# A change to a kernel

A Trainium2 kernel in raw Bass. Each change is traced through the code before it is run; then its result is given, and at the end why.

## The inputs

From the reference program:

~~~python
D_MODEL = 1024
BATCH = 1
SEQ = 1024
DEPTH = 1
CHUNK = 64
POOL_WIDTH = 512
POOL_WINDOWS = (2, 4, 8, 16)
POOL_GROUPS = len(POOL_WINDOWS)
POOL_GROUP_DIM = POOL_WIDTH // POOL_GROUPS
HEAD_DIM = 64
N_Q_HEADS = 8
N_KV_HEADS = 2
GQA_GROUP = N_Q_HEADS // N_KV_HEADS
WINDOW = 128
WINDOW_CHUNKS = WINDOW // CHUNK
ROPE_THETA = 500000.0
ROT_DIM = HEAD_DIM // 4
Q_WIDTH = N_Q_HEADS * HEAD_DIM
KV_WIDTH = N_KV_HEADS * HEAD_DIM
IN_WIDTH = POOL_WIDTH + Q_WIDTH + 2 * KV_WIDTH + 2 * D_MODEL
SPLITS = (POOL_WIDTH,
          POOL_WIDTH + Q_WIDTH,
          POOL_WIDTH + Q_WIDTH + KV_WIDTH,
          POOL_WIDTH + Q_WIDTH + 2 * KV_WIDTH,
          POOL_WIDTH + Q_WIDTH + 2 * KV_WIDTH + D_MODEL)
PEER_HEADS = 8
PEER_QDIM = 256
PEER_HALF = PEER_QDIM // 2
N_KEYS = 128
N_EXPERTS = N_KEYS * N_KEYS
PEER_TOPK = 16
PEER_BLOCK = 128
EPS = 1e-6
kernel_name = "chunk_causal_pool_swa_peer_hybrid"
_drawn_inputs = setup_inputs
def setup_inputs(seed: int = 0) -> dict:
    key = jax.random.key(seed)
    ks = jax.random.split(key, 17)
    f32 = jnp.float32
    n = lambda k, shape: jax.random.normal(k, shape, f32)
    return {
        "x": n(ks[0], (BATCH, SEQ, D_MODEL)),
        "g_mix": 1.0 + 0.02 * n(ks[1], (DEPTH, D_MODEL)),
        "w_in": n(ks[2], (DEPTH, D_MODEL, IN_WIDTH)) * D_MODEL ** -0.5,
        "w_pool_grp": n(ks[3], (DEPTH, POOL_GROUPS, POOL_GROUP_DIM, POOL_GROUP_DIM)) * POOL_GROUP_DIM ** -0.5,
        "pool_scale": 1.0 + 0.02 * n(ks[4], (DEPTH, POOL_WIDTH)),
        "attn_sinks": 0.5 * n(ks[5], (DEPTH, N_Q_HEADS)),
        "w_branch_pool": n(ks[6], (DEPTH, POOL_WIDTH, D_MODEL)) * POOL_WIDTH ** -0.5,
        "w_branch_attn": n(ks[7], (DEPTH, Q_WIDTH, D_MODEL)) * Q_WIDTH ** -0.5,
        "w_out": n(ks[8], (DEPTH, D_MODEL, D_MODEL)) * D_MODEL ** -0.5,
        "g_ffn": 1.0 + 0.02 * n(ks[9], (DEPTH, D_MODEL)),
        "w_peer_q": n(ks[10], (DEPTH, D_MODEL, PEER_HEADS * PEER_QDIM)) * D_MODEL ** -0.5,
        "peer_keys_1": n(ks[11], (DEPTH, N_KEYS, PEER_HALF)) * PEER_HALF ** -0.5,
        "peer_keys_2": n(ks[12], (DEPTH, N_KEYS, PEER_HALF)) * PEER_HALF ** -0.5,
        "expert_down": n(ks[13], (DEPTH, N_EXPERTS, D_MODEL)) * D_MODEL ** -0.5,
        "expert_up": n(ks[14], (DEPTH, N_EXPERTS, D_MODEL)) * PEER_HEADS ** -0.5,
        "g_final": 1.0 + 0.02 * n(ks[15], (D_MODEL,)),
    }
def setup_inputs(seed=0):
    import zlib
    import numpy as np
    out = dict(_drawn_inputs(seed))
    spreads = {}
    factors = {'g_mix': 2.83, 'pool_scale': 9.47, 'attn_sinks': 64.0, 'g_final': 23.536, 'g_ffn': 22.391}
    for name, (base, spread) in spreads.items():
        noise = np.random.default_rng([zlib.crc32(name.encode()), seed]).standard_normal(out[name].shape)
        drawn = base * np.exp(spread * noise) if base else spread * noise
        out[name] = __import__('jax').numpy.asarray(drawn.astype(out[name].dtype))
    for name, factor in factors.items():
        out[name] = (out[name] * factor).astype(out[name].dtype)
    return out
~~~

## The kernel

This version passes the check below. Parts that the changes do not touch are left out, as marked.

~~~python
from contextlib import ExitStack
import concourse.bass as bass
from concourse import mybir
import numpy as np
P = 128
D = 1024
KD = D // P
T = 1024
TG = 512
NG = T // TG
TT = TG // P
NBLK = T // P
# ... lines 13 to 17 left out
CH = 64
PH = 8
NK = 128
NPAIR = NK // 2
TOPK = 16
NSEL = PH * TOPK
EPS = 1e-6
DB = 3
ND = NBLK - DB
DT = ND * P
LEAD = (TT - DB) * P
DENSE = [*range(TT, NBLK), *range(DB, TT)]
SPLIT = ((0, 2), (2, ND))
# ... lines 31 to 33 left out
NBANK = 8
# ... lines 35 to 37 left out
U32 = mybir.dt.uint32
# ... lines 39 to 48 left out
C_IDENT = 0
C_PERM = C_IDENT + P
C_IOTA = C_PERM + P
NCONST = C_IOTA + P
# ... lines 53 to 58 left out
PRE = list(range(4, NPAIR, 10))
NPRE = 2 * len(PRE)
# ... lines 61 to 65 left out
FIRST_LATE = min(LATE.values())
# ... lines 67 to 110 left out
def bank_before():
    last, before = {}, {}
    for job, n in BANK_OF.items():
        before[job] = last.get(n)
        last[n] = job
    return before
BEFORE = bank_before()
NORMS = [(g, n) for g in range(NG) for n in range(2)]
ROOTS = {norm: ((0,), (1,), (2,), (3,)) for norm in NORMS}
ROOTS[0, 0] = ((0, 1), (2, 3))
ROOTS[1, 0] = ((0, 1, 2, 3),)
SCALES = {norm: ("dve", "dve", "act", "both") for norm in NORMS}
SCALES[0, 0] = ("dve", "pool", "act", "dve")
SCALES[1, 0] = ("act", "act", "act", "act")
def roots_until(g, n, t):
    before = sum(len(ROOTS[norm]) for norm in NORMS[:NORMS.index((g, n))])
    return before + [t in of for of in ROOTS[g, n]].index(True) + 1
def scales_until(engine, g, n, t):
    of = [who for norm in NORMS[:NORMS.index((g, n))] for who in SCALES[norm]] + list(SCALES[g, n][:t + 1])
# ... lines 130 to 132 left out
def mixer(nc, io, scr):
    with ExitStack() as ctx:
        room = (nc.sbuf_base + 31) // 32 * 32
        taken = [0]
        def place(name, shape, dt=F32, at=None):
            size = 4
            for n in shape[1:]:
                size *= n
            if at is None:
                at = taken[0]
                taken[0] += (size + 31) // 32 * 32
            return nc.alloc_sbuf_tensor_at(f"m_{name}", shape, dt, offset=room + at)
        def here():
            return taken[0]
        def sem(name):
            return ctx.enter_context(nc.semaphore(name))
        banks = [ctx.enter_context(nc.psum_tensor(f"bank{i}", [P, 512], F32)) for i in range(NBANK)]
        at_h = here()
        h = place("h", [P, ND, D])
        hlo = place("hlo", [P, ND, D], F32R, at_h)
        hT = place("hT", [P, KD, ND, P], F32R)
        end_h = room + here()
        const = place("const", [P, NCONST])
        sel_all = place("sel", [P, 2, ND, NSEL])
        gate_all = place("gate", [P, ND, NSEL])
        at_cols = here()
        end_choice = room + here()
        sel, gate = sel_all[:, :, 0:TT], gate_all[:, 0:TT]
# ... lines 161 to 182 left out
        zr = place("zr", [P, 2, TG])
        rot = place("rot", [P, 2, TG])
        yalo = place("yalo", [P, 4, TG], F32R, at_zr)
        at_q = here()
        q4 = place("q4", [P, 4, TG])
        mhi_of = [place("mhi0", [P, KD // 2, TG], F32R, at_q), place("mhi1", [P, KD // 2, TG], F32R, at_pT)]
# ... lines 189 to 194 stand in the diff
        vT_end = place("vT_end", [P, CH])
        v = place("v", [P, 2, TT, P], F32, at_h + 4 * TT * D)
        at_pr = here()
        pr = [place(f"pr{i}", [P, NH, P]) for i in range(2)]
        at_prT = here()
        prT = place("prT", [P, NH, P])
# ... lines 201 to 211 left out
        itop = place("itop", [P, 2, TT, TOPK], U32)
# ... lines 213 to 215 left out
        ctop_kept = place("ctop", [P, TT, TOPK], U32)
        cij = place("cij", [P, 2, TT, TOPK], U32)
        cijf_kept = place("cijf", [P, 2, TT, TOPK])
        spot = place("spot", [P, 2, TT, TOPK])
        gsm = place("gsm", [P, TT, PH])
        eidx = place("eidx", [P, TT, NSEL], I32)
        assert room + taken[0] <= nc.sbuf_usable_end, room + taken[0] - nc.sbuf_usable_end
        s12 = [place(f"s12_{i}", [P, 2, 2, TT, P], F32, at) for i, at in enumerate((at_pooled, at_yaT, at_sg, at_prT))]
        hits = [place(f"hits{i}", [P, TT * TOPK, TOPK], F32, at) for i, at in enumerate((at_sums, at_pr))]
        vlate = [place(f"vlate{i}", [P, TT, 2, TOPK], F32, at_gffn + 512 * i) for i in range(4)]
        ilate = [place(f"ilate{i}", [P, 2, TT, TOPK], U32, at_gffn + 2048 + 512 * i) for i in range(4)]
        hits_late = [hits[0], place("hits_late", [P, TT * TOPK, TOPK], F32, at_rope)]
        ident = const[:, C_IDENT:C_IDENT + P]
        temps = banks[TEMPS]
        first_now = temps[:, 0:TT * TOPK].rearrange("p (t k) -> p t k", t=TT)
        ctop_now = temps[:, 64:64 + TT * TOPK].bitcast(U32).rearrange("p (t k) -> p t k", t=TT)
        itop_now = temps[:, 128:128 + 2 * TT * TOPK].bitcast(U32).rearrange("p (i t k) -> p i t k", i=2, t=TT)
# ... lines 233 to 276 left out
        topk_done = sem("topk_done")
        hit_ready = sem("hit_ready")
        chosen = sem("chosen")
# ... lines 280 to 282 left out
        lead_in, lead_high, lead_low = sem("lead_in"), sem("lead_high"), sem("lead_low")
        pre_done, pre_kept = sem("pre_done"), sem("pre_kept")
        pre_out = [sem(f"pre_out{i}") for i in range(2)]
        last_chosen = sem("last_chosen")
        sel_turned, sel_kept = sem("sel_turned"), sem("sel_kept")
# ... lines 288 to 312 left out
        for m in range(KD):
            for i, name in enumerate(("gp", "ga")):
                frees[name, m] = (sig_ready, 2 * m + 1 + i, 2 * KD) if m > 1 else (early_kept, 2 * m + 1 + i, TT)
            frees["bp", m] = frees["ba", m] = (merged, m + 1, KD)
        for n in range(2 * PH):
            frees["pq", n] = (qd_ready, n + 1, 2 * PH)
# ... lines 319 to 324 stand in the diff
            return pr[t % 2][:, 4 * kv:4 * kv + 4]
        def scaled_place(g, n, t):
            return junk[t][:] if (g, n) == (1, 0) else h[:, t]
        def wait_scaled(eng, g, n, t):
            for engine, done in h_by.items():
# ... lines 330 to 332 left out
        def part_scaled(engine, g, n, t):
            who = SCALES[g, n][t]
            if who != "both":
                return slice(0, D)
            return slice(0, D // 2) if engine == "act" else slice(D // 2, D)
# ... lines 338 to 341 left out
        def wait_used(eng, n):
            g, i = divmod(n, NTILE)
            tile = TILES[i]
            if g == NG:
# ... lines 346 to 352 left out
        def _(sp):
# ... lines 354 to 356 left out
            def load_tile(n):
# ... lines 358 to 360 left out
                src = io["tiles"][i] if g < NG else io["downT"][2 * PRE[i // 2] + i % 2]
                sp.dma_start(raw[:, n % RING], src).then_inc(tile_in[n % RING], 16)
            load_x(0)
            for dst, src in ((const, io["const"]), (vecs, io["vecs"])):
                sp.dma_start(dst[:], src).then_inc(consts_in, 16)
# ... lines 366 to 369 left out
            for dst, src in ((wgrp, io["wgrp"]), (keys, io["keys"]), (gffn, io["gffn"])):
                sp.dma_start(dst[:], src).then_inc(late_in, 16)
            for g in range(NG):
                for i in range(NTILE):
# ... lines 374 to 383 left out
                    if i == TILE["pq", 6] and g + 1 == NG:
# ... lines 385 to 388 left out
                        sp.dma_start(x[:, 0], scr["h2T"]).then_inc(lead_in, 16)
                        sp.wait_ge(choice_out, 64)
                        sp.dma_start(sel_all[:, 0, TT], scr["sel1"][DB]).then_inc(lead_in, 16)
                        sp.dma_start(sel_all[:, 1, TT], scr["sel2"][DB]).then_inc(lead_in, 16)
                        sp.dma_start(gate_all[:, TT], scr["gate"][DB]).then_inc(lead_in, 16)
# ... lines 394 to 402 left out
            for i in range(NPRE):
                if NG * NTILE + RING + i < LAST:
                    load_tile(NG * NTILE + RING + i)
                sp.wait_ge(pre_kept, i + 1)
# ... lines 407 to 410 left out
            sp.wait_ge(lead_in, 64)
            for i in range(2):
                sp.wait_ge(pre_out[i], 8 * NPRE)
        @block.tensor
        def _(pe):
            pe.sem_inc(job_full, NJ)
            pe.wait_ge(consts_in, 16 * 2)
            for g in range(NG):
                def begin(*job):
                    before = BEFORE[job]
# ... lines 421 to 425 left out
                    if BANK_OF[job] == TEMPS and job[0] == "xo":
                        pe.wait_ge(pr_ready, (g + 1) * 2 * TT)
                        if g:
                            pe.wait_ge(hit_ready, 2 * g * PH)
# ... lines 430 to 513 left out
                for t in range(TT):
# ... lines 515 to 527 left out
                    for c in range(2):
                        of = slice(c * CH, (c + 1) * CH)
# ... lines 530 to 549 left out
                def out_term(k, t, n):
                    out = begin("xo", t, n) if k == 0 else bank("xo", t, n)
                    ts, ds = slice(t * P, (t + 1) * P), slice(n * 512, (n + 1) * 512)
# ... lines 553 to 562 left out
                for of, ks in (((0, 1), range(SPLIT_OUT, KD - 1)), ((0, 1), (KD - 1,)), ((2,), range(SPLIT_OUT, KD))):
                    weights("out", ks[-1])
                    for t in of:
# ... lines 566 to 578 left out
                def against_keys(n):
                    out = begin("ss", n)
                    pe.wait_ge(qd_ready, g * 2 * PH + n + 1)
                    for t in range(TT):
                        ins = nc.tensor.matmul(out[:, t * P:(t + 1) * P], qd[:, n % 4, t * P:(t + 1) * P],
                                               keys[:, n % 2], start=True, stop=True)
                    ins.then_inc(job_full, 1)
                project(("pq", 0), ("pq", 0), half=1)
                for n in range(2 * PH):
                    if n + 1 < 2 * PH:
                        project(("pq", n + 1), ("pq", n + 1))
# ... lines 590 to 595 stand in the diff
                pe.wait_ge(w_low, n + 1)
# ... lines 597 to 621 stand in the diff
            def tile_high(to):
                while made[0] < min(to, LAST):
                    n = made[0]
                    act.wait_ge(tile_in[n % RING], 16 * (n // RING + 1))
                    if n >= RING:
                        wait_used(act, n - RING)
                    nc.scalar.activation(whi[:, n % RING], raw[:, n % RING], ACT.Copy).then_inc(w_high, 1)
# ... lines 629 to 631 left out
            def root(g, n, of):
                act.wait_ge(var_ready, roots_until(g, n, of[0]))
                at = slice(of[0], of[-1] + 1)
                nc.scalar.activation(std[:, at], var[:, at], ACT.Sqrt).then_inc(std_ready, 1)
            def scaled(g, n, t):
                act.wait_ge(rinv_ready, roots_until(g, n, t))
                ds = part_scaled("act", g, n, t)
                nc.scalar.activation(scaled_place(g, n, t)[:, ds], x[:, t, ds], ACT.Copy,
                                     scale=rinv[:, t:t + 1]).then_inc(h_by["act"], 1)
            def sqrt_soon(of):
                nc.scalar.activation(small[:, 20:21], of, ACT.Sqrt, scale=0.0)
            def turned(g, n, ks=range(KD)):
                for k in ks:
# ... lines 645 to 647 left out
                    nc.scalar.activation(hT[:, k, 0:TT], by_tile(bank(*job)[:]), ACT.Copy, scale=gain).then_inc(hT_ready, 1)
                    if n and g == 0:
                        nc.scalar.activation(h32[:, k], bank(*job)[:, TG - LEAD:], ACT.Copy, scale=gain).then_inc(h32_ready, 1)
            def keep_raw(g, i, *job):
# ... lines 652 to 654 left out
                nc.scalar.activation(zr[:, i % 2], bank(*job)[:], ACT.Copy).then_inc(raw_ready, 1)
            def gates_exp(g):
                act.wait_ge(garg_ready, g + 1)
                nc.scalar.activation(gate[:], gate[:], ACT.Exp).then_inc(gexp_ready, 1)
# ... lines 659 to 672 left out
            nc.scalar.activation(mask[:], mask_in_f32[:], ACT.Copy).then_inc(mask_ready, 1)
            act.wait_ge(zeroed, 1)
            for g in range(NG):
# ... lines 676 to 678 left out
                for j in range(NPOOL):
# ... lines 680 to 682 left out
                    nc.scalar.activation(pT[:, j, PAD:], bank("p", j)[:], ACT.Copy).then_inc(p_ready, 1)
# ... lines 684 to 689 left out
                nc.scalar.activation(vT[:, 0:CH], vT_end[:], ACT.Copy).then_inc(vT_begun, 1)
                nc.scalar.activation(vT[:, CH:], bank("v")[:], ACT.Copy)
                act.wait_ge(vT_begun, g + 1)
                nc.scalar.activation(vT_end[:], bank("v")[:, TG - CH:], ACT.Copy).then_inc(vT_kept, 1)
                after("v")
                for j in range(4):
                    keep_raw(g, 1 + j, "q", j)
                    after("q", j)
                    if j == 0:
                        for c in range(2):
                            wait_job(act, g, "vT", c)
                            nc.scalar.activation(v[:, c].rearrange("p t c -> p (t c)"), bank("vT", c)[:], ACT.Copy).then_inc(v_ready, 1)
                def expon(t):
# ... lines 703 to 706 left out
                    if t == 0 and g:
                        act.wait_ge(chosen, FIRST_LATE)
# ... lines 709 to 711 left out
                    for hd in range(NH):
                        src = bank("sc", t, hd // 4)[:, hd % 4 * P:(hd % 4 + 1) * P]
                        nc.scalar.activation(pr_of(t, hd // 4)[:, hd % 4], src, ACT.Exp, bias=negm[:, hd:hd + 1], scale=HD ** -0.5,
                                             accum_out=rs[t % 2][:, hd:hd + 1]).then_inc(exp_ready, 1)
                def keep_early(t):
                    wait_job(act, g, *EARLY[t])
                    nc.scalar.activation(sg[:, t // 2, t % 2], bank(*EARLY[t])[:], ACT.Copy).then_inc(early_kept, 1)
# ... lines 719 to 723 left out
                for t in range(TT):
# ... lines 725 to 728 left out
                    nc.scalar.activation(yaT[:, :, t * P:(t + 1) * P],
                                         bank("pv", t)[:].rearrange("p (j c) -> p j c", j=4), ACT.Copy).then_inc(yaT_ready, 1)
# ... lines 731 to 734 left out
                def merge_high(m):
# ... lines 736 to 740 left out
                    nc.scalar.activation(mhi(m), sg[:, m % 2, 0], ACT.Copy).then_inc(m_high, 1)
                for m in range(KD):
                    for i, n in enumerate(("gp", "ga")):
                        src = sg[:, m, i] if m < 2 else bank(n, m)[:]
# ... lines 745 to 749 left out
                        nc.scalar.activation(sg[:, m % 2, i], src, ACT.Sigmoid).then_inc(sig_ready, 1)
# ... lines 751 to 773 left out
                def keep_q(n):
# ... lines 775 to 777 left out
                    nc.scalar.activation(qd[:, n % 4], bank("pq", n)[:], ACT.Copy).then_inc(qd_ready, 1)
                    after("pq", n)
                more = g + 1 < NG
                keep_q(0)
                for n in range(2 * PH):
                    if n + 1 < 2 * PH:
# ... lines 784 to 787 left out
                    nc.scalar.activation(s12[n // 4][:, n // 2 % 2, n % 2].rearrange("p t c -> p (t c)"), bank("ss", n)[:],
                                         ACT.Copy).then_inc(ss_ready, 1)
# ... lines 790 to 797 left out
                        for t in {12: (0, 1), 13: (2, 3)}.get(n, ()):
                            scaled(g + 1, 0, t)
                    if not more and n == 7:
                        act.wait_ge(lead_in, 64)
                        nc.scalar.activation(hT[:, :, TT], x[:, 0].rearrange("p (k n) -> p k n", k=KD),
# ... lines 803 to 810 stand in the diff
                    act.wait_ge(pre_out[i % 2], 16 * (i // 2))
                for half, (a, b) in enumerate(SPLIT):
# ... lines 813 to 823 stand in the diff
            def link(ins):
                own[0] += 1
                ins.then_inc(pool_own, 1)
                pool.wait_ge(pool_own, own[0])
            def tile_low(to):
                while made[0] < min(to, LAST):
                    n = made[0]
                    pool.wait_ge(w_high, n + 1)
                    nc.gpsimd.tensor_tensor(wlo[:, n % RING], raw[:, n % RING], whi[:, n % RING].bitcast(F32),
                                            ALU.subtract).then_inc(w_low, 1)
                    made[0] += 1
            def pool_mean(g, j):
                pool.wait_ge(p_ready, g * NPOOL + j + 1)
                src, lo = pT[:, j], 0
                for i in range(j + 1):
                    lo += 1 << i
                    dst = sums[:, i % 2]
                    link(nc.gpsimd.tensor_tensor(dst[:, lo:], src[:, lo:], src[:, lo - (1 << i):PAD + TG - (1 << i)], ALU.add))
                    src = dst
                head = src[:, PAD:2 * PAD]
                link(nc.gpsimd.tensor_tensor(head, head, rope[:, R_CNT + j * PAD:R_CNT + (j + 1) * PAD], ALU.mult))
                link(nc.gpsimd.tensor_scalar(src[:, PAD:], src[:, PAD:], 1.0 / (2 << j), None, ALU.mult))
                nc.gpsimd.tensor_tensor(pooled[:, j], src[:, PAD:], pT[:, j, PAD:], ALU.subtract).then_inc(pooled_ready, 1)
                pool.wait_ge(pooled_ready, g * NPOOL + j + 1)
            def choose(g, hd, i, between=None):
                cols = slice(hd * TOPK, (hd + 1) * TOPK)
                of = hits if g + 1 == NG or hd < FIRST_LATE else hits_late
                if (g, hd) == (NG - 1, PH - 1):
                    return
                pool.wait_ge(hit_ready, g * 2 * PH + 2 * hd + i + 1)
                hit = of[i][:].rearrange("p (t k) j -> p t k j", t=TT)
                link(nc.gpsimd.tensor_tensor(hit, hit, itopf[:, i].unsqueeze(2)
# ... lines 856 to 858 left out
                for n in (8, 4, 2, 1):
                    dst = hit[:, :, :, 0:n] if n > 1 else sel[:, i, :, cols].unsqueeze(3)
# ... lines 861 to 863 left out
                if g + 1 == NG:
                    pool.sem_inc(chosen, 1)
# ... lines 866 to 869 left out
                nc.gpsimd.tensor_copy(eidx[:, :, cols], scaled).then_inc(chosen, 1)
                pool.wait_ge(chosen, g * PH + hd + 1)
            def keep_choice(g):
                pool.wait_ge(topk_done, g + 1)
                of = slice(g * TT, (g + 1) * TT)
                for name, src in (("sel1", sel[:, 0]), ("sel2", sel[:, 1]), ("eidx", eidx[:]), ("gate", gate[:])):
                    if name != "eidx" or g + 1 < NG:
                        pool.dma_start(scr[name][of].rearrange("t p n -> p t n"), src).then_inc(choice_out, 16)
# ... lines 878 to 882 left out
            for g in range(NG):
# ... lines 884 to 920 left out
                if g + 1 == NG:
                    for hd in range(PH):
                        choose(g, hd, 0)
                        tile_low(made[0] + 1)
                        if hd == 2:
                            pool.wait_ge(lead_high, 1)
                            nc.gpsimd.tensor_tensor(*(v.rearrange("p (k n) -> p k n", k=KD) for v in (hlo[:, TT], x[:, 0])),
                                                    hT[:, :, TT].bitcast(F32), ALU.subtract).then_inc(lead_low, 1)
# ... lines 929 to 942 left out
        def _(dve):
            own = [0]
            def link(ins):
                own[0] += 1
                ins.then_inc(dve_own, 1)
                dve.wait_ge(dve_own, own[0])
# ... lines 949 to 953 left out
            def norm_start(g, n, of):
                dve.wait_ge(ssq_ready, roots_until(g, n, of[0]))
                at = slice(of[0], of[-1] + 1)
                nc.vector.tensor_scalar(var[:, at], ssq[:, at], 1.0 / D, EPS, ALU.mult, ALU.add).then_inc(var_ready, 1)
            def norm_end(g, n, of):
                dve.wait_ge(std_ready, roots_until(g, n, of[0]))
# ... lines 960 to 969 left out
            def turned_low(g, n, k):
# ... lines 971 to 975 left out
                nc.vector.scalar_tensor_tensor(out=hlo[:, 0:TT, k * P:(k + 1) * P], in0=by_tile(bank(*job)[:]), scalar=gain,
                                               in1=hT[:, k, 0:TT].bitcast(F32), op0=ALU.mult, op1=ALU.subtract).then_inc(hT_low, 1)
# ... lines 978 to 997 left out
            def top_pairs(g, hd, values, places, to, low_parts=None, firsts=None):
# ... lines 999 to 1004 left out
                cols = slice(hd * TOPK, (hd + 1) * TOPK)
# ... lines 1006 to 1037 left out
                iota = const[:, C_IOTA:C_IOTA + TOPK]
# ... lines 1039 to 1043 left out
            def last_choice(i):
                hit = hits[i][:].rearrange("p (t k) j -> p t k j", t=TT)
                dve.wait_ge(hit_ready, (NG * PH - 1) * 2 + i + 1)
                link(nc.vector.tensor_tensor(hit, hit, itopf[:, i].unsqueeze(2).to_broadcast([P, TT, TOPK, TOPK]), ALU.mult))
                nc.vector.tensor_reduce(sel[:, i, :, (PH - 1) * TOPK:], hit, AX.X, ALU.add).then_inc(last_chosen, 1)
            def gates_start():
                by_head = gate[:].rearrange("p t (h k) -> p t h k", h=PH)
                link(nc.vector.tensor_copy(gsm[:], by_head[:, :, :, 0]))
                nc.vector.tensor_tensor(by_head, by_head, gsm[:].unsqueeze(3).to_broadcast([P, TT, PH, TOPK]),
                                        ALU.subtract).then_inc(garg_ready, 1)
            def gates_end(g):
# ... lines 1055 to 1058 left out
                nc.vector.tensor_tensor(by_head, by_head, gsm[:].unsqueeze(3).to_broadcast([P, TT, PH, TOPK]),
                                        ALU.mult).then_inc(topk_done, 1)
                dve.wait_ge(topk_done, g + 1)
# ... lines 1062 to 1070 left out
            for g in range(NG):
# ... lines 1072 to 1077 left out
                for i in range(5):
# ... lines 1079 to 1083 left out
                    nc.vector.tensor_tensor(to, rot[:, 0], rot[:, 1], ALU.add).then_inc(roped, 1)
                    dve.wait_ge(roped, g * 5 + i + 1)
                sink = vecs[:, V_SINK:V_SINK + NH]
                def maxima(t):
# ... lines 1088 to 1096 left out
                    nc.vector.tensor_tensor(sarg, sink, mx, ALU.subtract).then_inc(m_ready, 1)
                    dve.wait_ge(m_ready, g * TT + t + 1)
                def ya_low(t):
                    dve.wait_ge(yaT_ready, g * TT + t + 1)
                    ts = slice(t * P, (t + 1) * P)
                    nc.vector.tensor_tensor(yalo[:, :, ts], bank("pv", t)[:].rearrange("p (j c) -> p j c", j=4),
                                            yaT[:, :, ts].bitcast(F32), ALU.subtract).then_inc(yaT_low, 1)
                def shares(t):
                    dve.wait_ge(exp_ready, g * 9 * TT + 9 * t + 1)
                    link(nc.vector.tensor_copy(es_now, es[t % 2]))
                    for kv in range(2):
                        of = slice(4 * kv, 4 * kv + 4)
# ... lines 1109 to 1117 left out
                for t in range(TT):
# ... lines 1119 to 1125 left out
                    nc.vector.scalar_tensor_tensor(out=yplo[:, t], in0=bank("grp", t)[:],
                                                   scalar=vecs[:, V_PSCALE + t:V_PSCALE + t + 1],
                                                   in1=ypT[:, t].bitcast(F32), op0=ALU.mult, op1=ALU.subtract).then_inc(yp_low, 1)
# ... lines 1129 to 1131 left out
                def merge_low(m):
                    dve.wait_ge(m_high, g * KD + m + 1)
                    nc.vector.tensor_tensor(mlo[:, m], sg[:, m % 2, 0], mhi(m).bitcast(F32), ALU.subtract).then_inc(m_low, 1)
                for m in range(KD):
# ... lines 1136 to 1140 left out
                    nc.vector.tensor_tensor(sg[:, m % 2, 0], sg[:, m % 2, 0], sg[:, m % 2, 1], ALU.add).then_inc(merged, 1)
# ... lines 1142 to 1162 left out
                def add_mixed(t):
                    for n in range(2):
                        wait_job(dve, g, "xo", t, n)
                        part = x[:, t, n * 512:(n + 1) * 512]
                        nc.vector.tensor_tensor(part, part, bank("xo", t, n)[:], ALU.add).then_inc(x2_ready, 1)
# ... lines 1168 to 1192 left out
                for hd in range(PH):
# ... lines 1194 to 1196 left out
                        top_keys(g, hd, vlate[hd - FIRST_LATE], ilate[hd - FIRST_LATE])
                    else:
                        last = more and hd == FIRST_LATE - 1
                        firsts, places = (None, itop) if last else (first_now, itop_now)
                        top_keys(g, hd, vtop, places, firsts)
                        if more and hd == 2:
# ... lines 1203 to 1213 stand in the diff
SOON = 8
# ... lines 1215 to 1220 stand in the diff
def of_vector(u):
    return (u + 1) // QV
# ... lines 1223 to 1250 stand in the diff
        quad_done, quad_kept = sem("quad_done"), sem("quad_kept")
        block = ctx.enter_context(nc.Block())
        @block.sync
        def _(sp):
            late["first_loads"](sp)
            for c in range(NTC):
                sp.wait_ge(quad_kept, QUADS * (c + 1))
                dst = scr["table"][:, :, c].rearrange("q p n -> p q n")
                src = out[:, c % 2].rearrange("p q e t -> p q (e t)")
                if c == NTC - 1:
                    sp.dma_start(dst[:, 0:SOON], src[:, 0:SOON]).then_inc(first_out, 16)
                    dst, src = dst[:, SOON:], src[:, SOON:]
                sp.dma_start(dst, src).then_inc(chunk_out[c % 2], 16)
        @block.tensor
        def _(pe):
            for u in range(NQUAD):
# ... lines 1267 to 1271 left out
                if u >= ROH:
                    pe.wait_ge(quad_kept, u - ROH + 1)
                for t in range(4):
                    ins = nc.tensor.matmul(banks[u % ROH][:, t * P:(t + 1) * P], hot[:, u % ROH, 1, t],
                                           hot[:, u % ROH, 0, t], start=True, stop=True)
# ... lines 1277 to 1283 stand in the diff
                    act.wait_ge(chunk_out[c % 2], 16 * (c // 2))
                if u + SPLIT_AHEAD == NQUAD:
                    act.wait_ge(late["tdown_in"][0], 16)
                    nc.scalar.activation(late["tdown_hi"][:, 0], late["tdown"][:, 0], ACT.Copy).then_inc(late["down_high"], 1)
                act.wait_ge(quad_done, u + 1)
                nc.scalar.activation(out[:, c % 2].rearrange("p q e t -> p (q e) t")[:, :, t:t + 4],
                                     banks[u % ROH][:].rearrange("p (t i) -> p i t", t=4), ACT.Copy).then_inc(quad_kept, 1)
        @block.vector
        def _(dve):
            split = [0]
            def link(ins):
# ... lines 1295 to 1312 stand in the diff
                    dve.wait_ge(first_by_pool, of_pool(QG * (s - 1) - 1))
                    dve.wait_ge(first_by_vector, of_vector(QG * (s - 1) - 1))
                link(nc.vector.tensor_tensor(low_raw, iota[:, 0:LOWS].unsqueeze(1).to_broadcast([P, TQ, LOWS]),
                                             digits[:, 1, ts].unsqueeze(2).to_broadcast([P, TQ, LOWS]), ALU.is_equal))
                nc.vector.tensor_tensor(low_hot[:, s % 2], low_raw, cols[:, 1, ts].unsqueeze(2).to_broadcast([P, TQ, LOWS]),
                                        ALU.mult).then_inc(low_ready, 1)
                nc.vector.tensor_tensor(turns(high_hot[:, s % 2])[:, :, 0:TV - 4], highs.to_broadcast([P, QG // QV, TV - 4, HIGHS]),
# ... lines 1320 to 1332 stand in the diff
                    dve.wait_ge(quad_done, u - ROH + 1)
                of = cols[:, 2, 4 * u:4 * u + 4]
                nc.vector.tensor_tensor(hot[:, u % ROH, 1], iota.unsqueeze(1).to_broadcast([P, 4, P]),
                                        of.unsqueeze(2).to_broadcast([P, 4, P]), ALU.is_equal).then_inc(second_ready, 1)
                if by_vector(u):
                    dve.wait_ge(low_ready, s + 1)
                    dve.wait_ge(high_ready, 2 * s + 2)
                    nc.vector.tensor_tensor(hot[:, u % ROH, 0].rearrange("p t (a b) -> p t a b", b=LOWS),
                                            thigh[:, s % 2, u % QG // QV].unsqueeze(3).to_broadcast([P, 4, HIGHS, LOWS]),
                                            low_hot[:, s % 2, t:t + 4].unsqueeze(2).to_broadcast([P, 4, HIGHS, LOWS]),
                                            ALU.mult).then_inc(first_by_vector, 1)
        @block.gpsimd
        def _(pool):
            for u in range(NQUAD):
                s, t = u // QG, u % QG * 4
# ... lines 1348 to 1351 left out
                if u >= ROH:
                    pool.wait_ge(quad_done, u - ROH + 1)
                nc.gpsimd.tensor_tensor(hot[:, u % ROH, 0].rearrange("p t (a b) -> p t a b", b=LOWS),
                                        low_hot[:, s % 2, t:t + 4].unsqueeze(2).to_broadcast([P, 4, HIGHS, LOWS]),
                                        high_hot[:, s % 2, t:t + 4].unsqueeze(3).to_broadcast([P, 4, HIGHS, LOWS]),
                                        ALU.mult).then_inc(first_by_pool, 1)
            pool.wait_ge(first_by_pool, of_pool(NQUAD - 1))
            pool.wait_ge(late["down_high"], 1)
            nc.gpsimd.tensor_tensor(late["tdown_lo"][:, 0], late["tdown"][:, 0], late["tdown_hi"][:, 0].bitcast(F32),
                                    ALU.subtract).then_inc(late["down_low"], 1)
RU = 8
# ... lines 1363 to 1377 left out
def places_of_experts(nc, io, scr, kept, ctx):
    taken = [kept["end_h"]]
    def sb(name, shape, dt=F32):
        at = taken[0]
        size = 4
# ... lines 1383 to 1386 left out
        return nc.alloc_sbuf_tensor_at(name, shape, dt, offset=at)
    def sem(name):
        return ctx.enter_context(nc.semaphore(name))
    late = {}
# ... lines 1391 to 1395 left out
        late[name] = [sb(f"{name}0", shape, dt)]
# ... lines 1397 to 1408 left out
        late[name] = sb(f"e_{name}", shape, dt)
# ... lines 1410 to 1414 left out
    def first_loads(sp):
# ... lines 1416 to 1420 left out
        sp.dma_start(late["gate"][:], scr["gate"][0:DB].rearrange("t p n -> p t n")).then_inc(late["gate_in"], 16)
# ... lines 1422 to 1429 left out
def halves(p, q, half=1):
    return 2 * (2 * p + q) + half + 1
def experts(nc, io, scr, kept, late):
# ... lines 1433 to 1439 left out
    with ExitStack() as ctx:
        def sem(name):
            return ctx.enter_context(nc.semaphore(name))
# ... lines 1443 to 1630 left out
        def _(act):
# ... lines 1632 to 1645 left out
            def expert_gelu(p, q, half):
                cols = slice(SPLIT[half][0] * P, SPLIT[half][1] * P)
                src, dst = down_out(half), weight_place(p, q, half)
                if p in PRE:
# ... lines 1650 to 1652 left out
                    src = w[:, q, cols]
# ... lines 1654 to 1656 left out
            def weights_high(p, q, half):
                cols = slice(SPLIT[half][0] * P, SPLIT[half][1] * P)
# ... lines 1659 to 1734 left out
        def _(dve):
            link_count = [0]
            def link(ins):
                link_count[0] += 1
                ins.then_inc(norm_own, 1)
                dve.wait_ge(norm_own, link_count[0])
            def row(n):
                kind, b, k = ROWS[n]
                dve.wait_ge(up_in[n % RU], 16 * (n // RU + 1))
                src = up[:, n % RU]
# ... lines 1745 to 1757 left out
                else:
                    dve.wait_ge(row_used, n)
                    ins = nc.vector.scalar_tensor_tensor(out=acc[:], in0=src, scalar=act_of[:, b, k:k + 1], in1=acc[:],
# ... lines 1761 to 1809 left out
            def weights_rest(p, q, half):
                cols = slice(SPLIT[half][0] * P, SPLIT[half][1] * P)
# ... lines 1812 to 1884 left out
def build(nc, io):
    scr = {n: nc.dram_tensor(f"all_{n}", shape, dt, kind="Internal").ap() for n, shape, dt in (
# ... lines 1887 to 1889 left out
    kept = mixer(nc, io, scr)
    with ExitStack() as ctx:
        late = places_of_experts(nc, io, scr, kept, ctx)
# ... lines 1893 to 1908 left out
    rot, half = HD // 4, HD // 8
# ... lines 1910 to 1945 left out
def kernel(**inputs):
# ... lines 1947 to 1950 left out
    io = {n: nc.dram_tensor(f"in_{n}", a.shape, F32, kind="ExternalInput").ap() for n, a in arrays.items()}
    io["out"] = nc.dram_tensor("out", (NBLK, P, D), F32, kind="ExternalOutput").ap()
# ... lines 1953 to 1955 left out
~~~

## The check

Each version is built for the chip and then run in the instruction-level simulator with its race detector on. The run must end, and the outputs must be finite and agree with the reference within bounds. A version can fail by a data race, a semaphore race, a deadlock, NaN or inf, wrong values, a read of memory that it has not written, or a refusal by the build. The simulator fills memory that was never written with NaN and refuses most reads of bytes that still belong to an earlier tile.

## Change 1, to the kernel above

~~~diff
--- before.py
+++ after.py
@@ -189,6 +189,7 @@
         junk = [place(f"junk{i}", [P, D], F32, at) for i, at in enumerate((at_q, at_q + 4 * D, at_zr, at_zr + 4 * D))]
         carry = place("carry", [P, NPOOL, PAD])
         cols = place("cols", [P, 3, DT], F32, at_cols)
+        digits = place("digits", [P, 2, DT], F32, at_cols + 4 * 3 * DT)
         pre = place("pre", [P, 2, DT], F32, at_q)
         kT = place("kT", [P, CH + TG])
         vT = place("vT", [P, CH + TG], F32, at_q + 4 * (3 * TG - CH))
@@ -319,6 +320,8 @@
             frees["ss", n] = (ss_ready, n + 1, 2 * PH)
         def bank(*job):
             return banks[BANK_OF[job]]
+        def turned_to(of):
+            return ((banks[0], banks[1]), (banks[6], banks[1][:, P:]), (banks[2], banks[3]))[of]
         def temps_used(g):
             return 2 * (g * PH + (FIRST_LATE - 1 if g + 1 < NG else PH))
         def pr_of(t, kv):
@@ -590,6 +593,11 @@
                     against_keys(n)
                 pe.wait_ge(ss_ready, g * 2 * PH + 2 * PH)
                 pe.wait_ge(qd_ready, g * 2 * PH + 2 * PH)
+            def turn_cols(of, src):
+                for t in range(ND):
+                    ins = nc.tensor.transpose(turned_to(of)[t // 4][:, t % 4 * P:(t % 4 + 1) * P], src[:, t], ident)
+                    if t in (3, ND - 1):
+                        ins.then_inc(sel_turned, 1)
             pe.wait_ge(lead_low, 1)
             for i in range(NPRE):
                 n = NG * NTILE + i
@@ -597,25 +605,24 @@
                 if i >= PRE_BANKS // 2:
                     pe.wait_ge(pre_kept, i - PRE_BANKS // 2 + 1)
                 for half, (a, b) in enumerate(SPLIT):
+                    if half and i == NPRE - 1:
+                        pe.wait_ge(lead_in, 64)
+                        pe.wait_ge(pre_kept, NPRE - 2)
+                        pe.wait_ge(chosen, NG * PH - 1)
+                        pe.wait_ge(last_chosen, 1)
+                        turn_cols(0, sel_all[:, 0])
                     out = banks[2 * i % PRE_BANKS + half][:, 0:(b - a) * P].rearrange("p (t c) -> p t c", c=P)
                     for k in range(KD):
                         at = slice(k * P, (k + 1) * P)
                         ins = term(out, whi[:, n % RING, at], wlo[:, n % RING, at], hT[:, k, a:b], hlo[:, a:b, at],
                                    k == 0, k == KD - 1)
                 ins.then_inc(pre_done, 1)
-            pe.wait_ge(lead_in, 64)
-            pe.wait_ge(pre_kept, NPRE)
-            pe.wait_ge(chosen, NG * PH - 1)
-            pe.wait_ge(last_chosen, 1)
-            for n in range(3 * ND):
-                if n == ND:
-                    pe.wait_ge(topk_done, NG)
-                if n == 2 * ND:
-                    pe.wait_ge(last_chosen, 2)
-                src = (sel_all[:, 0], gate_all[:], sel_all[:, 1])[n // ND][:, n % ND]
-                ins = nc.tensor.transpose(banks[n // 4][:, n % 4 * P:(n % 4 + 1) * P], src, ident)
-                if n % 4 == 3 or n + 1 == 3 * ND:
-                    ins.then_inc(sel_turned, 1)
+            pe.wait_ge(pre_kept, NPRE - 1)
+            pe.wait_ge(last_chosen, 2)
+            turn_cols(2, sel_all[:, 1])
+            pe.wait_ge(sel_kept, 2)
+            pe.wait_ge(topk_done, NG)
+            turn_cols(1, gate_all[:])
         @block.scalar
         def _(act):
             made = [0]
@@ -803,8 +810,14 @@
                                              ACT.Copy).then_inc(lead_high, 1)
                 if more:
                     turned(g + 1, 0)
+            def keep_cols(of, before):
+                for i, size in enumerate((4 * P, DT - 4 * P)):
+                    act.wait_ge(sel_turned, before + i + 1)
+                    nc.scalar.activation(cols[:, of, i * 4 * P:i * 4 * P + size], turned_to(of)[i][:, 0:size],
+                                         ACT.Copy).then_inc(sel_kept, 1)
             for i in range(NPRE):
                 if i == NPRE - 1:
+                    keep_cols(0, 0)
                     gates_exp(NG - 1)
                 act.wait_ge(pre_done, i + 1)
                 if i >= 2:
@@ -813,11 +826,10 @@
                     ins = nc.scalar.activation(pre[:, i % 2, a * P:b * P], banks[2 * i % PRE_BANKS + half][:, 0:(b - a) * P], ACT.Copy)
                 ins.then_inc(pre_kept, 1)
                 tile_high(NG * NTILE + i + RING + 1)
-            flat = cols[:].rearrange("p i n -> p (i n)")
-            for n in range(0, 3 * DT, 512):
-                act.wait_ge(sel_turned, n // 512 + 1)
-                size = min(512, 3 * DT - n)
-                nc.scalar.activation(flat[:, n:n + size], banks[n // 512][:, 0:size], ACT.Copy).then_inc(sel_kept, 1)
+            keep_cols(2, 2)
+            act.wait_ge(pre_kept, NPRE)
+            nc.scalar.activation(banks[ROH][:, 0:P], const[:, C_IOTA:C_IOTA + P], ACT.Copy)
+            keep_cols(1, 4)
         @block.gpsimd
         def _(pool):
             own, made = [0], [0]
@@ -1203,11 +1215,15 @@
                             dve.wait_ge(h2_ready, DB)
                             norm_end(g + 1, 0, range(TT))
                         top_pairs(g, hd, vtop, places, hits, g + 1 if last else None, firsts)
+            last_choice(0)
             gates_start()
-            last_choice(0)
+            last_choice(1)
             gates_end(NG - 1)
-            last_choice(1)
-    return {"const": const, "cols": cols, "at_hot": end_choice + 4 * 3 * DT, "gate": gate_all, "hT": hT, "hlo": hlo, "end_h": end_h, "end_choice": end_choice}
+            dve.wait_ge(sel_kept, 2)
+            link(nc.vector.tensor_scalar(digits[:, 1], cols[:, 0], 0.5 - LOWS / 2, TO_LOWS, ALU.add, ALU.add))
+            link(nc.vector.tensor_scalar(digits[:, 0], digits[:, 1], TO_LOWS, None, ALU.subtract))
+            nc.vector.tensor_tensor(digits[:, 1], cols[:, 0], digits[:, 0], ALU.subtract)
+    return {"const": const, "cols": cols, "digits": digits, "iota": banks[ROH][:, 0:P], "at_hot": end_choice + 4 * 5 * DT, "gate": gate_all, "hT": hT, "hlo": hlo, "end_h": end_h, "end_choice": end_choice}
 TC = 64
 NTC = DT // TC
 QUADS = TC // 4
@@ -1215,6 +1231,8 @@
 SPLIT_AHEAD = 16
 HIGHS, LOWS = 16, 8
 QG, QV = 10, 5
+ROH = 4
+TO_LOWS = LOWS * 1.5 * 2.0 ** 23
 TQ, TV = 4 * QG, 4 * QV
 def by_vector(u):
     return u % QV == QV - 1
@@ -1223,28 +1241,23 @@
 def of_pool(u):
     return u + 1 - of_vector(u)
 def gate_table(nc, io, scr, kept, late):
-    ROH = 4
     NQUAD = NTC * QUADS
-    const, cols = kept["const"], kept["cols"]
+    cols, digits = kept["cols"], kept["digits"]
     chunk_out, first_out = late["chunk_out"], late["first_out"]
     with ExitStack() as ctx:
         def sem(name):
             return ctx.enter_context(nc.semaphore(name))
         hot = nc.alloc_sbuf_tensor_at("hot", [P, ROH, 2, 4, P], F32, offset=kept["at_hot"])
-        at_digits = kept["at_hot"] + ROH * 2 * 4 * P * 4
-        digits = nc.alloc_sbuf_tensor_at("digits", [P, 2, DT], F32, offset=at_digits)
-        assert at_digits + 2 * DT * 4 <= late["split_at"] and NQUAD % QG == 0
-        whole = nc.alloc_sbuf_tensor_at("whole", [P, DT], U32, offset=late["free_at"])
+        assert kept["at_hot"] + ROH * 2 * 4 * P * 4 <= late["split_at"] and NQUAD % QG == 0
         high_hot = nc.alloc_sbuf_tensor_at("high_hot", [P, 2, TQ, HIGHS], F32, offset=late["free_at"] + 4 * D)
         low_hot = nc.alloc_sbuf_tensor_at("low_hot", [P, 2, TQ, LOWS], F32, offset=late["free_at"] + 4 * D + 4 * 2 * TQ * HIGHS)
         out = nc.alloc_sbuf_tensor_at("t_out", [P, 2, NPAIR, 2, TC], F32, offset=late["out_at"])
         banks = [ctx.enter_context(nc.psum_tensor(f"tbank{i}", [P, 512], F32)) for i in range(ROH)]
         tiota = ctx.enter_context(nc.psum_tensor("tiota", [P, 512], F32))
-        iota = tiota[:, 0:P]
+        iota = kept["iota"]
         low_raw = tiota[:, P:P + TQ * LOWS].rearrange("p (t b) -> p t b", b=LOWS)
         thigh = ctx.enter_context(nc.psum_tensor("thigh", [P, 2, QG // QV, 4, HIGHS], F32))
-        iota_ready = sem("t_iota_ready")
-        digits_ready, split_ready = sem("digits_ready"), sem("split_ready")
+        split_ready = sem("split_ready")
         low_ready, high_ready = sem("low_ready"), sem("high_ready")
         first_by_pool, first_by_vector = sem("first_by_pool"), sem("first_by_vector")
         second_ready = sem("second_ready")
@@ -1277,7 +1290,6 @@
                 ins.then_inc(quad_done, 1)
         @block.scalar
         def _(act):
-            nc.scalar.activation(iota, const[:, C_IOTA:C_IOTA + P], ACT.Copy).then_inc(iota_ready, 1)
             for u in range(NQUAD):
                 c, t = u // QUADS, u % QUADS * 4
                 if t == 0 and c >= 2:
@@ -1295,18 +1307,12 @@
                 split[0] += 1
                 ins.then_inc(split_ready, 1)
                 dve.wait_ge(split_ready, split[0])
-            def digits_of(at):
-                link(nc.vector.tensor_copy(whole[:, at], cols[:, 0, at]))
-                link(nc.vector.tensor_scalar(whole[:, at], whole[:, at], LOWS - 1, None, ALU.bitwise_and))
-                link(nc.vector.tensor_copy(digits[:, 1, at], whole[:, at]))
-                nc.vector.tensor_tensor(digits[:, 0, at], cols[:, 0, at], digits[:, 1, at], ALU.subtract).then_inc(digits_ready, 1)
             def hots_of_digits(s):
                 def turns(ap):
                     return ap.rearrange("p (h t) a -> p h t a", t=TV)
                 ts = slice(s * TQ, (s + 1) * TQ)
                 highs = iota[:, 0:P:LOWS].unsqueeze(1).unsqueeze(1)
                 of = turns(digits[:, 0, ts].unsqueeze(2).to_broadcast([P, TQ, HIGHS]))
-                dve.wait_ge(digits_ready, 2 if s else 1)
                 if s:
                     dve.wait_ge(low_ready, s)
                 if s >= 2:
@@ -1320,13 +1326,9 @@
                                         of[:, :, 0:TV - 4], ALU.is_equal).then_inc(high_ready, 1)
                 nc.vector.tensor_tensor(thigh[:, s % 2], highs.to_broadcast([P, QG // QV, 4, HIGHS]),
                                         of[:, :, TV - 4:], ALU.is_equal).then_inc(high_ready, 1)
-            dve.wait_ge(iota_ready, 1)
-            digits_of(slice(0, TQ))
             hots_of_digits(0)
             for u in range(NQUAD):
                 s, t = u // QG, u % QG * 4
-                if u == 2:
-                    digits_of(slice(TQ, DT))
                 if u % QG == QG // 2 and s + 1 < NQUAD // QG:
                     hots_of_digits(s + 1)
                 if u >= ROH:
~~~

### Trace

1. The hunks, in order.
- a. Adds `digits` [P,2,DT] at `at_cols + 4*3*DT`, just after `cols`.
- b. `turned_to(of)`: of 0 gives banks 0 and 1; of 1 gives bank 6 and `banks[1][:, P:]`; of 2 gives banks 2 and 3.
- c. `turn_cols`: ND transposes, `sel_turned` +1 at t=3 and t=ND-1.
- d. PE: `turn_cols(0)` moves inside the last pre trip, then `turn_cols(2)` and `turn_cols(1)` follow, with new waits.
- e. ACT: `keep_cols`, with `keep_cols(0,0)` before `gates_exp`.
- f. ACT: `keep_cols(2,2)`, iota copy into `banks[ROH][:, 0:P]`, `keep_cols(1,4)`.
- g. DVE: tail reordered, digits computed in the mixer, `at_hot` moved by 2·DT floats.
- h. `ROH`=4 and `TO_LOWS` become global.
- i to l. `gate_table` drops `whole`, `digits_of`, `iota_ready`, `digits_ready` and the ACT iota copy; `iota` = `kept["iota"]`.

2. Constants. ND=5, DT=640. PRE = 4,14,...,54, so NPRE=12. PRE_BANKS is in the lines left out. The new code transposes into banks 0,1 between the halves of trip 11 after `pre_kept ≥ 10`. That fits PRE_BANKS=6: trip 9 uses 18%6 = banks 0,1, trip 10 uses 2,3, trip 11 uses 22%6 = 4,5. The following steps take 6 as a reading, not as a printed fact.

3. `turn_cols(0)`: t=0..3 fill bank 0, t=4 goes to bank 1 columns 0:128. Are these banks free? ACT's copies of trip 9 end with the increment that makes `pre_kept` 10, and PE waits `pre_kept, NPRE - 2` = 10. `sel[:,0]` is written by pool and by `last_choice(0)`, covered by `chosen ≥ 15` and `last_chosen ≥ 1`; slot TT is covered by `lead_in ≥ 64`. These waits are carried over from the old code.

4. Deadlock? PE at trip 11, half 1, needs `pre_kept ≥ 10` (ACT trips 0..9, which need only `pre_done` ≤ 10) and `last_chosen ≥ 1`. `last_choice(0)` is now first in the DVE tail and needs only `hit_ready`. ACT at i=11 runs `keep_cols(0,0)` on `sel_turned` 1 and 2, both issued by PE before `pre_done` 12. `gates_exp` needs `garg_ready` from `gates_start`, which has no ACT dependency. `last_choice(1)` precedes `gates_end`. DVE's `sel_kept ≥ 2` is met before `gates_exp`. PE's last waits, `sel_kept ≥ 2` and `topk_done ≥ 2`, are met once `gates_end` runs. The chain has no cycle.

5. Counts. `sel_turned` goes 1,2 (of 0), 3,4 (of 2), 5,6 (of 1); `keep_cols` uses before = 0, 2, 4, which match. Every increment comes from PE matmuls, and the Trainium skill, "PSUM — Partial Sum Buffer", states that MATMULs complete in program order, so each value has one meaning. `sel_kept` is incremented only by ACT.

6. `turn_cols(2)` writes banks 2,3 after `pre_kept ≥ 11`, the end of ACT's reads of trip 10. `turn_cols(1)` writes bank 6 and bank 1 columns 128:256. ACT's read of bank 1 columns 0:128 is the second `sel_kept` increment, and `pe.wait_ge(sel_kept, 2)` orders the write after it. Bank 6 may be `temps` (TEMPS is not printed). DVE's uses of `temps` precede `gates_end`, and PE waits on `topk_done ≥ 2`. Slices: `banks[1][:, P:][:, 0:128]` is written and `[:, 0:size]` with size 128 is read, the same columns.

7. Placement of `cols` and `digits`. `cols[:,0]` is now written by ACT earlier, before `gates_exp` and before PE's second half of trip 11 is finished. `at_cols` starts after `gate_all`, over tensors in the lines left out. At that time the live data include `hT`, `hlo`, `whi`/`wlo`, `pre`, `hits`, `itopf` and `gsm`. Does `cols[:,0]` or `digits` overlap one of them? `digits` spans bytes 7680 to 12800 past `at_cols`. What lies there is not printed, so this stays open. The `keep_cols(0,0)` write follows `lead_high`'s read of `x[:,0]` on ACT, and `lead_low` through PE's wait.

8. DVE digits. `cols[:,0]` is read after `sel_kept ≥ 2`, and both `tensor_scalar` ops are linked. The third op reads `digits[:,0]` after the link and overwrites `digits[:,1]`, whose reader has completed. Arithmetic: TO_LOWS = 12·2^23 = 1.5·2^26, where the fp32 spacing is 8. For c = 8a+b, c − 3.5 = 8a + (b − 3.5) with the offset between −3.5 and 3.5, so the sum rounds to 8a with no tie. c=0 gives 0, c=7 gives 0, c=8 gives 8, c=127 gives 120. Low digit = c − 8a, equal to the old `bitwise_and`. If the first add is held in fp32, c − 3.5 is exact. All operands are SBUF fp32.

9. Iota copy on ACT into bank 4, columns 0:128. The latest earlier accesses to bank 4 are PE's trip 11 half 0 write and ACT's own copy of it. `act.wait_ge(pre_kept, NPRE)` waits for ACT's half-1 copy to complete, and the ScalarE queue is strict FIFO, so the half-0 read precedes it. PE wrote bank 4 before `pre_done` 12, which ACT waited on. Concurrent PE writes go to banks 6 and 1 only.

10. Crossing into `gate_table`. The last digits op and the iota copy carry no increment, and `iota_ready` and `digits_ready` are gone. The old code already read `cols` in `gate_table` with no printed wait on `sel_kept`, so ordering rests on the end of the mixer's Block; the Trainium skill does not say what that end does. The new reads cross the same boundary.

11. The `iota` handle. `banks[ROH]` belongs to the mixer's `ExitStack` and is freed at return. `gate_table` allocates `tbank0..3`, then `tiota`, which would take the fifth bank, index 4, if allocation restarts at bank 0. Reads go through the `bank4` handle at columns 0:128, written under that name in step 9. `low_raw` is written through `tiota` at columns 128:448, disjoint bytes, and both by DVE only. Does allocating `tiota` over those bytes, or using a freed handle, draw a refusal from builder or simulator? The deciding code is not printed. The `is_equal` for `low_raw` has one PSUM input (`iota`) as before, and PE writes only banks 0..3.

12. Space. `at_hot` grows by 5120 bytes and the assert loses `2*DT*4` = 5120 bytes, so the bound against `split_at` is the same total as before. `hot` now starts where `digits` ends, at 12800 bytes.

13. Weighing. No printed line gives a certain fault. The open risks, in order of meeting, are the freed `bank4` handle at build or at read (step 11), an overlap of the earlier `cols`/`digits` writes with live mixer tensors (step 7), and the unsignalled crossing (step 10). The riskiest new access that printed lines decide is the PE write into bank 1 columns 128:256, closed by `pe.wait_ge(sel_kept, 2)`. The forecast is a pass, with moderate confidence.

Verdict before the run: it passes the check (chance of passing: 62 in 100).

### Result

The version passed the check. It also gave the right result on a Trainium2 chip.

## Why change 1 passed

A near version read memory that it had not written, or went out of bounds:

~~~text
RuntimeError: Attempt to read data for psum tensor tiota (id: 13) accessed memory that's potentially conflicting with
  - bank4 (line 149, 
~~~

From that version to this one:

~~~diff
--- before.py
+++ after.py
@@ -1224,5 +1224,5 @@
             link(nc.vector.tensor_scalar(digits[:, 0], digits[:, 1], TO_LOWS, None, ALU.subtract))
             nc.vector.tensor_tensor(digits[:, 1], cols[:, 0], digits[:, 0], ALU.subtract)
-    return {"const": const, "cols": cols, "digits": digits, "at_hot": end_choice + 4 * 5 * DT, "gate": gate_all, "hT": hT, "hlo": hlo, "end_h": end_h, "end_choice": end_choice}
+    return {"const": const, "cols": cols, "digits": digits, "iota": banks[ROH][:, 0:P], "at_hot": end_choice + 4 * 5 * DT, "gate": gate_all, "hT": hT, "hlo": hlo, "end_h": end_h, "end_choice": end_choice}
 TC = 64
 NTC = DT // TC
@@ -1255,5 +1255,5 @@
         banks = [ctx.enter_context(nc.psum_tensor(f"tbank{i}", [P, 512], F32)) for i in range(ROH)]
         tiota = ctx.enter_context(nc.psum_tensor("tiota", [P, 512], F32))
-        iota = tiota[:, 0:P]
+        iota = kept["iota"]
         low_raw = tiota[:, P:P + TQ * LOWS].rearrange("p (t b) -> p t b", b=LOWS)
         thigh = ctx.enter_context(nc.psum_tensor("thigh", [P, 2, QG // QV, 4, HIGHS], F32))
~~~

The weakest point is the iota table, whose writer moved from `gate_table` into the mixer. ACT now writes it as `nc.scalar.activation(banks[ROH][:, 0:P], const[:, C_IOTA:C_IOTA + P], ACT.Copy)`, with ROH = 4, so under the name `bank4`. In `gate_table` the four `tbank` tensors are followed by `tiota`, and the message shows that `tiota` lies over `bank4`.

The near version kept `iota = tiota[:, 0:P]`. With the old ACT copy removed, no instruction writes columns 0:128 under the name `tiota`; the printed code writes `tiota` only through `low_raw`, columns 128:448. Its read of `iota`, likely the `is_equal` of `hots_of_digits(0)`, met bytes last written as `bank4`: "read data for psum tensor tiota ... potentially conflicting with bank4". The rule comes from the check and the message: most reads of bytes that still belong to an earlier tile are refused.

This version returns `"iota": banks[ROH][:, 0:P]` and sets `iota = kept["iota"]`, so writer and reader use one name. `low_raw` is written through `tiota` before it is read and does not overlap columns 0:128. In the kernel before the change, the ACT copy into `tiota[:, 0:P]` with `iota_ready` protected that line. Both names address the same bytes, so the near version would likely read correct values on a chip (not run).

The trace in hindsight. Step 11 decided it: reads go through `bank4` at columns 0:128, written under that name, with `low_raw` disjoint at 128:448. No step's conclusion is shown false. One remark in step 4 is too narrow: ACT's trips 0..9 do not need only `pre_done`, since they also wait at `act.wait_ge(pre_out[i % 2], 16 * (i // 2))` and, through `tile_high`, on `tile_in`.

The pass settles step 11's doubt: neither build nor simulator refused the freed handle. The message confirms that `tiota` overlaps `bank4`. The possible overlap of `cols` and `digits` with live tensors (step 7) and the crossing without `iota_ready` and `digits_ready` (step 10) drew no report from the check. Steps 2, 3, 6 and 9 rested on the guess PRE_BANKS = 6; steps 6, 7 and 10 rested on left-out lines. Step 11 did not say what a read through `tiota` would have met.

To carry over. When the write of a PSUM table moves into an earlier phase and a later phase allocates a new tensor over the same bank, check that the later reads use the handle under which the bytes were written, and that writes under the new name touch other columns.
